# A change to a kernel

A Trainium2 kernel in Tile. Each change is traced through the code before it is run; then its result is given, and at the end why.

## The inputs

From the reference program:

~~~python
D_MODEL = 1024
BATCH = 1
SEQ = 512
DEPTH = 2
N_MIXERS = 2
N_NSA_LAYERS = (DEPTH + 1) // 2
N_RG_LAYERS = DEPTH // 2
EPS = 1e-6
NSA_HEADS = 16
NSA_GROUPS = 4
NSA_HPG = NSA_HEADS // NSA_GROUPS
HEAD_DIM = 64
CMP_STRIDE = 16
CMP_BLOCK = 2 * CMP_STRIDE
CMP_HIDDEN = 256
SEL_BLOCK = 64
SEL_TOP_N = 8
WINDOW = 512
Q_BLOCK = 128
N_BRANCH = 3
Q_DIM = NSA_HEADS * HEAD_DIM
KV_DIM = NSA_GROUPS * HEAD_DIM
NSA_IN = Q_DIM + 6 * KV_DIM + N_BRANCH * NSA_HEADS
RNN_WIDTH = 1408
RNN_BLOCKS = 16
RNN_BLOCK_W = RNN_WIDTH // RNN_BLOCKS
CONV_WIDTH = 4
RG_C = 8.0
FFN_HIDDEN = ((8 * D_MODEL // 3 + 255) // 256) * 256
kernel_name = "hybrid_nsa_rglru_block"
_drawn_inputs = setup_inputs
def setup_inputs(seed: int = 0) -> dict:
    key = jax.random.key(seed)
    ks = jax.random.split(key, 24)
    nrm = lambda k, shape, s: jax.random.normal(k, shape, jnp.float32) * s
    D, NN, NR = D_MODEL, N_NSA_LAYERS, N_RG_LAYERS
    a0 = jax.random.uniform(ks[20], (NR, RNN_WIDTH), jnp.float32, 0.9, 0.999)
    s0 = a0 ** (1.0 / RG_C)
    return {
        "x": nrm(ks[0], (BATCH, SEQ, D), 1.0),
        "c": nrm(ks[1], (BATCH, D), 1.0),
        "ada_w": nrm(ks[2], (DEPTH, D, 6 * D), 0.5 * D ** -0.5),
        "ada_b": nrm(ks[3], (DEPTH, 6 * D), 0.02),
        "norm1_g": 1.0 + nrm(ks[4], (DEPTH, D), 0.1),
        "norm2_g": 1.0 + nrm(ks[5], (DEPTH, D), 0.1),
        "nsa_w_in": nrm(ks[6], (NN, D, NSA_IN), D ** -0.5),
        "nsa_w_out": nrm(ks[7], (NN, Q_DIM, D), Q_DIM ** -0.5),
        "nsa_cmp_pos": nrm(ks[8], (NN, 2, CMP_BLOCK, HEAD_DIM), 0.1),
        "nsa_cmp_w1": nrm(ks[9], (NN, 2, CMP_BLOCK * HEAD_DIM, CMP_HIDDEN), (CMP_BLOCK * HEAD_DIM) ** -0.5),
        "nsa_cmp_w2": nrm(ks[10], (NN, 2, CMP_HIDDEN, HEAD_DIM), CMP_HIDDEN ** -0.5),
        "nsa_q_gain": 1.0 + nrm(ks[11], (NN, HEAD_DIM), 0.1),
        "nsa_k_gain": 1.0 + nrm(ks[12], (NN, N_BRANCH, HEAD_DIM), 0.1),
        "rg_w_in": nrm(ks[13], (NR, D, 2 * RNN_WIDTH), D ** -0.5),
        "rg_conv_w": nrm(ks[14], (NR, CONV_WIDTH, RNN_WIDTH), CONV_WIDTH ** -0.5),
        "rg_conv_b": nrm(ks[15], (NR, RNN_WIDTH), 0.02),
        "rg_w_a": nrm(ks[16], (NR, RNN_BLOCKS, RNN_BLOCK_W, RNN_BLOCK_W), RNN_BLOCK_W ** -0.5),
        "rg_b_a": nrm(ks[17], (NR, RNN_BLOCKS, RNN_BLOCK_W), 0.02),
        "rg_w_x": nrm(ks[18], (NR, RNN_BLOCKS, RNN_BLOCK_W, RNN_BLOCK_W), RNN_BLOCK_W ** -0.5),
        "rg_b_x": nrm(ks[19], (NR, RNN_BLOCKS, RNN_BLOCK_W), 0.02),
        "rg_lam": jnp.log(s0) - jnp.log1p(-s0),
        "rg_w_out": nrm(ks[21], (NR, RNN_WIDTH, D), RNN_WIDTH ** -0.5),
        "ffn_w_in": nrm(ks[22], (DEPTH, D, 2 * FFN_HIDDEN), D ** -0.5),
        "ffn_w_out": nrm(ks[23], (DEPTH, FFN_HIDDEN, D), FFN_HIDDEN ** -0.5),
    }
def setup_inputs(seed=0):
    import zlib
    import numpy as np
    out = dict(_drawn_inputs(seed))
    spreads = {}
    factors = {'nsa_cmp_pos': 5.393,
     'nsa_q_gain': 8.0,
     'nsa_k_gain': 8.0,
     'rg_conv_b': 2.905,
     'rg_b_a': 58.665,
     'rg_b_x': 23.326}
    for name, (base, spread) in spreads.items():
        noise = np.random.default_rng([zlib.crc32(name.encode()), seed]).standard_normal(out[name].shape)
        drawn = base * np.exp(spread * noise) if base else spread * noise
        out[name] = __import__('jax').numpy.asarray(drawn.astype(out[name].dtype))
    for name, factor in factors.items():
        out[name] = (out[name] * factor).astype(out[name].dtype)
    return out
~~~

## The kernel

This version passes the check below. Parts that the changes do not touch are left out, as marked.

~~~python
import numpy as np
from contextlib import ExitStack, contextmanager
from functools import partial
import concourse.bass as bass
import concourse.tile as tile
from concourse import mybir
F32 = mybir.dt.float32
F32R = mybir.dt.float32r
BF16 = mybir.dt.bfloat16
AF = mybir.ActivationFunctionType
OP = mybir.AluOpType
AX = mybir.AxisListType.X
PSUM = bass.MemoryType.PSUM
D = 1024
S = 512
KT = D // 128
NT = S // 128
ALL = slice(0, S)
HALVES = (slice(0, S // 2), slice(S // 2, S))
EPS = 1e-6
NEG = -1e30
GROUPS = 4
HPG = 4
HD = 64
NCMP = S // 16 - 1
RW = 1408
RT = RW // 128
BW = 88
FH = 2816
HT = FH // 128
def rg_order():
    order, edge = [], []
    for j in range(RT):
        ch = list(range(128 * j, 128 * j + 128))
        p, q = -(128 * j) % BW, (128 * j + 128) % BW
        edge.append((p, q))
        if j % 2 == 0:
            left, full, right = ch[:p], ch[p:128 - q], ch[128 - q:]
            ch = right + full[:64 - q] + left + full[64 - q:]
        order += ch
    return np.array(order), edge
RG_ORDER, RG_EDGE = rg_order()
def gate_sources(j):
    if j % 2:
        return [[(j, 0, 128)], [(j - 1, 0, 64), (j + 1, 64, 64)]]
    return [[(k, 0, 128)] for k in (j - 1, j, j + 1) if 0 <= k < RT]
VEC = {}
def _vec_layout():
    o = 0
    for name, n in (("ada_b", 96), ("n1", 16), ("n2", 16), ("cw", 44), ("cb", 11),
                    ("ba", 11), ("bx", 11), ("lam", 11), ("qg", 1), ("kg", 3), ("pos", 32)):
        VEC[name] = o
        o += n
    return o
NVEC = _vec_layout()
def step(name):
    def wrap(f):
        def run(self, *a, **k):
            with self.pri(name):
                return f(self, *a, **k)
        return run
    return wrap
class Split:
    def __init__(self, parts):
        self.parts = parts
    def __getitem__(self, s):
        for c, hi, lo in self.parts:
            if c.start <= s.start and s.stop <= c.stop:
                t = slice(s.start - c.start, s.stop - c.start)
                return hi[:, t], lo[:, t]
        raise IndexError(s)
class Build:
    def __init__(self, ctx, tc, ins, out):
        self.ctx, self.tc, self.nc = ctx, tc, tc.nc
        self.ins, self.out = ins, out
        pool = lambda name, **k: ctx.enter_context(tc.tile_pool(name=name, bufs=1, **k))
        self.const = pool("const")
        self.big = pool("big")
        self.wp = pool("wp")
        self.wk = pool("wk")
        self.ps = pool("ps", space=PSUM)
        self.rot = 0
    hold = None
    per_chunk = 1
    PRIORITY = {
        "ada1": -140, "ada2": -20, "ck": -60, "cmp": -60, "comb": 90, "exp": -170, "fill": -6, "first2": -40,
        "first4": -20, "gates": -60, "gproj": -25, "idle": -40, "krms": -20, "kt": 60, "late": 30, "lo": -300, "max": 20,
        "mod1": -100, "mod2": 40, "mod3": -66, "nsc1": -41, "nsc2": -40, "pres3": -20, "psplit": 10, "pv": 15,
        "q": -9, "qk": -33, "qr": 20, "res": 140, "scale": 60, "scan": -300, "turn": -8, "up": -100, "ws2": -20, "tsum": -40, "hsplit": -30
    }
    phase = 0
    @contextmanager
    def pri(self, name):
        off = self.PRIORITY.get(f"{name}{self.phase}", self.PRIORITY.get(name, 0))
        self.tc.cur_priority -= off
        yield
        self.tc.cur_priority += off
    SLOTS = {"A": 24, "B": 28, "K": 8, "T": 9}
    KW = 1056
    def slot(self, tag, dt=F32, name=None, w=512):
        t = self.big.tile([128, self.KW if tag == "K" else 512], dt, name=name or f"slot{tag}", tag=tag,
                          bufs=self.SLOTS[tag])
        return t[:, :w]
    def pair(self, dt=F32, name=None):
        t = self.slot("K", dt, name, 1024)
        return t[:, :512], t[:, 512:]
    BANKS = {"mm": 1, "sc": 3, "tr": 3, "pv": 1}
    ROT = ["mm", "sc", "tr", "sc", "tr", "sc", "tr", "pv"]
    TAGS = ["tr", "tr", "tr", "pv", "mm", "sc", "sc", "sc"]
    def bank(self, tag=None):
        if tag is None:
            tag = self.ROT[self.rot % 8]
            self.rot += 1
        return self.ps.tile([128, 512], F32, name="bank_" + tag, tag=tag, bufs=self.BANKS[tag])
    def setup(self):
# ... lines 116 to 118 left out
        for n in range(KT):
            self.x.append(self.slot("A", name="x"))
            nc.sync.dma_start(self.x[n], self.ins["x"][:, n])
            if n >= KT - 2:
                self.early.append(self.raw(self.ins["ada_w"][0, KT * (n - KT + 2)], D, True))
        self.vec = c.tile([128, NVEC], F32, name="vec")
        nc.sync.dma_start(self.vec, self.ins["vec"])
        self.ones = c.tile([128, 128], F32, name="ones")
        nc.vector.memset(self.ones, 1.0)
        self.cond = c.tile([128, D], F32, name="cond")
        b = [self.bank("sc") for _ in range(2)]
        self.idle_bank = self.bank("mm")
        nc.scalar.activation(self.cond[:, 0:1], self.ones[:, 0:1], AF.Silu)
        self.warm(8, self.ones)
        for h in range(2):
            nc.tensor.matmul(b[h], self.ones[:1], row[:, 512 * h:512 * h + 512], start=True, stop=True)
        for h in range(2):
            nc.scalar.activation(self.cond[:, 512 * h:512 * h + 512], b[h], AF.Silu)
        self.mhalf = c.tile([128, 16], F32, name="mhalf")
        nc.vector.memset(self.mhalf, -0.5)
        self.ident = c.tile([128, 128], F32, name="ident")
# ... lines 140 to 142 left out
        self.identb = c.tile([128, 128], BF16, name="identb")
        nc.vector.tensor_copy(self.identb, self.ident)
        z = self.slot("T")
        nc.vector.memset(z, 0.0)
# ... lines 147 to 152 left out
        m = self.mask = c.tile([128, 640], BF16, name="mask")
# ... lines 154 to 158 left out
        self.valid = c.tile([128, 1], F32, name="valid")
# ... lines 160 to 162 left out
    def warm(self, n, src):
        for _ in range(n):
            self.nc.tensor.matmul(self.idle_bank[:, :128], self.ones, src[:, :128], start=True, stop=True)
    def load_x(self, behind):
        self.x = []
        for n in range(KT):
            self.x.append(self.slot("A", name="x"))
            d = self.nc.sync.dma_start(self.x[n], self.ins["x"][:, n])
            self.after(d.ins, behind.ins.name)
    def v(self, name, i, n=1):
        return self.vec[:, VEC[name] + i:VEC[name] + i + n]
    def raw(self, src, w, wide=False):
        t = self.slot("K", name="adaw", w=1024) if wide else self.wp.tile([128, 1024], F32, name="wraw", bufs=4)
        d = self.nc.sync.dma_start(t[:src.shape[0], :w], src)
        if self.hold is not None:
            self.after(d.ins, self.hold.ins.name)
        return t
    def behind(self):
        for l, m, n in self.todo[:self.per_chunk]:
            self.todo.pop(0)
            with self.pri("ada"):
                self.ada(l, m, n, self.behind_on)
    def chunk(self, src, w, how="av"):
# ... lines 186 to 188 left out
        for c in (slice(0, cut), slice(cut, w)):
            n = c.stop - c.start
            hi = self.wp.tile([128, 512], F32R, name="whi", bufs=6)[:, :n]
            lo = self.wp.tile([128, 512], F32R, name="wlo", bufs=6)[:, :n]
            with self.pri("ws"):
                self.split(r[:, c], hi, lo, how)
            parts.append((c, hi, lo))
        self.behind()
        return Split(parts)
    def split(self, full, hi, lo, how="av"):
        nc = self.nc
        if how[0] == "a":
            nc.scalar.activation(hi, full, AF.Copy)
        elif how[0] == "v":
            nc.vector.tensor_copy(hi, full)
        else:
            nc.gpsimd.tensor_scalar(hi, full, 1.0, 1.0, op0=OP.mult, op1=OP.mult)
        e = nc.vector if how[1] == "v" else nc.gpsimd
        e.tensor_tensor(lo, full, hi.bitcast(F32), op=OP.subtract)
    def mm3(self, out, w, x, first, last, **k):
        mm = partial(self.nc.tensor.matmul, **k)
        a = mm(out, w[0], x[0], start=first, stop=False)
        mm(out, w[0], x[1], start=False, stop=False)
        return a, mm(out, w[1], x[0], start=False, stop=last)
    def ada(self, l, m, n, engine, w=None):
        nc = self.nc
        if (l, m) not in self.mod:
            self.mod[l, m] = self.const.tile([128, KT], F32, name=f"mod{l}{m}")
        mod = self.mod[l, m][:, n:n + 1]
        if w is None:
            w = self.raw(self.ins["ada_w"][l, KT * m + n], D)
        done = engine.scalar_tensor_tensor(w, w, 1.0, self.cond, op0=OP.mult, op1=OP.mult, accum_out=mod)
        engine.tensor_tensor(mod, mod, self.v("ada_b", 48 * l + KT * m + n), op=OP.add)
        return done
    def rsqrt(self, v, n):
        r = self.wk.tile([128, 16], F32, name="rs_r", bufs=4)[:, :n]
        self.nc.gpsimd.tensor_tensor(r, v, self.mhalf[:, :n], op=OP.pow)
        return r
    def sq_add(self, n, engine, cs=ALL, apart=(KT - 1,)):
# ... lines 228 to 230 left out
        if n == 0:
            self.sq[cs.start] = [t]
            if cs is ALL:
                self.sq[HALVES[1].start] = [t[:, HALVES[1]]]
        elif n in apart:
# ... lines 236 to 240 left out
    def norm_scale(self, cs=ALL, behind=None, warm=None):
# ... lines 242 to 244 left out
        R = self.bank()
        p = R[:, w:w + nt] if w < 512 else self.bank()[:, :nt]
        parts = self.sq[cs.start]
        for i, t in enumerate(parts):
            for j in range(nt):
                nc.tensor.matmul(p[:, j:j + 1], t[:, 128 * j:128 * j + 128], self.ones[:, 0:1],
                                 start=i == j == 0, stop=t is parts[-1] and j == nt - 1,
                                 skip_group_check=True)
        v = self.wk.tile([128, NT], F32, name="nv", bufs=2)[:, :nt]
        m = nc.vector.tensor_scalar(v, p, 1.0 / D, EPS, op0=OP.mult, op1=OP.add)
        if behind is not None:
            self.after(m.ins, behind.ins.name)
        r = self.rsqrt(v, nt)
        dg = self.slot("T")[:, :w].rearrange("p (a b) -> p a b", a=nt)
        d = nc.vector.tensor_tensor(dg, self.ident[:, None, :].to_broadcast([128, nt, 128]),
                                    r[:, :, None].to_broadcast([128, nt, 128]), op=OP.mult)
        if warm:
            self.after(d.ins, warm[0].ins.name)
            self.warm(warm[1], parts[-1])
        m = nc.tensor.matmul(R[:, :w], self.ones, dg.rearrange("p a b -> p (a b)"), start=True, stop=True)
        if warm:
            with self.pri("idle"):
                self.warm(warm[2], dg.rearrange("p a b -> p (a b)"))
        return R[:, :w]
    def hh_tile(self, n, R, A, B, cs=ALL, to=None, t=None):
        nc = self.nc
        if t is None:
            t = self.slot("T")[:, cs]
        d = nc.vector.tensor_tensor(t, self.x[n][:, cs], R, op=OP.mult)
        if n == 0:
            self.first_hh = d
        nc.scalar.activation(t, t, AF.Identity, bias=B[:, n:n + 1], scale=A[:, n:n + 1])
        hi, lo = to or (self.slot("A", F32R, "hh"), self.slot("A", F32R, "hh"))
        self.split(t, hi[:, cs], lo[:, cs])
        return hi, lo
    @step("mod")
    def modulate(self, l, which, cs, R=None):
        if cs.start == 0:
            self.hh = [None] * KT
        if R is None:
            R = self.norm_scale(cs)
        A = self.make_A(l, which)
        keep = None
        if (l, which) in self.BLOCKWISE:
            keep = [self.slot("B", name="xb") for _ in range(KT // 2)]
            self.kept[cs.start] = keep
        for n in range(KT):
            t = keep and keep[n % 4][:, 256 * (n // 4):256 * (n // 4) + 256]
            self.hh[n] = self.hh_tile(n, R, A, self.mod[l, 0 if which == 1 else 3], cs, self.hh[n], t)
    BLOCKWISE = ((0, 2), (1, 2))
    PLAIN = (3, 3)
# ... lines 296 to 316 left out
    def ffn_blocks(self, l, last):
# ... lines 318 to 326 left out
        def weight(full):
            hi = self.wp.tile([128, 512], F32R, name="whi", bufs=6)
            lo = self.wp.tile([128, 512], F32R, name="wlo", bufs=6)
            with self.pri("ws"):
                self.split(full, hi, lo)
            return hi, lo
        def load(j):
            p = J[j] = Pair()
            v, g = self.raw(src[j], 1024), self.raw(src[HT + j], 1024)
            p.a11, p.a12, p.a21, p.a22 = v[:, :512], v[:, 512:], g[:, :512], g[:, 512:]
            p.s1, p.s2, p.s4 = (self.slot("B", name="ws") for _ in range(3))
            with self.pri("wsum"):
                nc.vector.tensor_tensor(p.s1, p.a21, p.a22, op=OP.add)
                nc.vector.tensor_tensor(p.s2, p.s1, p.a11, op=OP.subtract)
                nc.vector.tensor_tensor(p.a21, p.a11, p.a21, op=OP.subtract)
                nc.vector.tensor_tensor(p.s4, p.a12, p.s2, op=OP.subtract)
            if j % 2 and l == 0:
                self.behind()
        def product(i, full, out, first=False, last=False):
            w = weight(full)
            for k in range(KT // 2):
                s = slice(128 * k, 128 * k + 128)
                self.mm3(out, (w[0][:, s], w[1][:, s]), self.right[i][k], first and k == 0,
                         last and k == KT // 2 - 1, skip_group_check=True)
        def run(i, j):
            p = J[j]
            if i == 1:
                p.ab = self.bank()
                product(1, p.a11, p.ab[:, a_], first=True)
                p.st = self.slot("T", name="st")
                nc.scalar.activation(p.st[:, a_], p.ab[:, a_], AF.Copy)
# ... lines 358 to 362 left out
            elif i == 5:
                p.c = self.bank()[:, a_]
                product(5, p.s1, p.c, first=True)
                p.s = self.slot("T", name="s")
                nc.scalar.activation(p.s[:, a_], p.c, AF.Copy)
# ... lines 368 to 370 left out
            elif i == 3:
                product(3, p.s4, p.c, last=True)
            elif i == 7:
                product(7, p.a21, p.ab[:, a_])
# ... lines 375 to 378 left out
            elif i == 4:
                product(4, p.a22, p.ab[:, a_], last=True)
                nc.vector.tensor_tensor(p.f[:, a_], p.f[:, a_], p.ab[:, a_], op=OP.mult)
                h.append(p.f)
# ... lines 383 to 390 left out
        for t, w in more:
            plain[t] = self.bank()
            w = w or self.chunk(src[t], 1024)
            for k in range(KT):
# ... lines 395 to 415 left out
        for j in range(HT):
            if j < 8:
                t = self.pair(F32R, "h")
            else:
                t = [self.slot("B" if j < HT - 1 else "T", F32R, "h") for _ in range(2)]
            with self.pri("hsplit"):
                self.split(h[j], *t)
            h[j] = t
        self.project_out(self.ins["ffn_out"][l], h, self.mod[l, 5], None if last else (1, 1), 2)
    def flush(self, *upto):
        while any(t[:2] in upto for t in self.todo):
            self.behind()
    @step("first")
    def first(self, src, ts):
        w = [self.chunk(src[t], 1024) for t in ts]
        p = [self.bank() for _ in w]
        for cs in HALVES:
            for k in range(KT):
                x = [t[:, cs] for t in self.hh[k]]
                for i in range(len(w)):
                    self.mm3(p[i][:, cs], w[i][128 * k:128 * k + 128], x, k == 0, k == KT - 1,
                             skip_group_check=True)
        return p
    def make_A(self, l, which, cols=slice(0, 8)):
        A = self.A.get((l, which))
        if A is None:
            A = self.A[l, which] = self.const.tile([128, 8], F32, name=f"A{l}{which}")
        o = VEC["n1" if which == 1 else "n2"] + 8 * l
        m = 1 if which == 1 else 4
        self.nc.vector.scalar_tensor_tensor(A[:, cols], self.mod[l, m][:, cols], 1.0,
                                            self.vec[:, o:o + 8][:, cols], op0=OP.add, op1=OP.mult)
        return A
    def residual(self, n, psum, gate, cs=ALL):
        x = self.x[n][:, cs]
        self.nc.vector.scalar_tensor_tensor(x, psum[:, cs], gate[:, n:n + 1], x, op0=OP.mult, op1=OP.add)
    def ffn(self, l, last):
# ... lines 452 to 460 left out
        for j in range(HT):
            p = []
            for t in (j, HT + j):
                if t not in early:
                    w = self.chunk(src[t], 1024)
                    early[t] = self.bank()
                    for k in range(KT):
                        self.mm3(early[t], w[128 * k:128 * k + 128], self.hh[k], k == 0, k == KT - 1)
# ... lines 469 to 476 left out
    def project_out(self, src, h, gate, then, ahead=1):
        K = len(h)
        step = 1 if K > 16 else 2
        for n0 in [0] + list(range(ahead, KT - step)) + [KT - step]:
            ns = range(n0, n0 + (step if n0 == KT - step else 1 if n0 else ahead))
            b = [self.bank() for _ in ns]
            w = {}
            self.per_chunk = 1 if n0 > 1 or K > 16 else 0
            for cs in HALVES if len(b) == KT - n0 and then is not None else (ALL,):
                order = [(n, k) for n in ns for k in range(K)] if n0 else [(n, k) for k in range(K) for n in ns]
                for n, k in order:
# ... lines 488 to 493 left out
                    self.mm3(p[:, cs], w[n, k // 8][o:o + 128], [t[:, cs] for t in h[k]],
                             k == 0, k == K - 1, skip_group_check=True)
                    if k < K - 1:
                        continue
                    with self.pri("pres"):
                        self.residual(n, p, gate, cs)
                    if then is None:
                        self.nc.sync.dma_start(self.out[n][:, cs], self.x[n][:, cs])
                    else:
                        self.sq_add(n, self.nc.gpsimd, cs)
                if cs is not ALL and then is not None:
                    if cs.start == 0:
                        self.flush(*{1: ((1, 1), (1, 0)), 2: ((1, 4), (1, 3))}[then[1]])
                    self.modulate(*then, cs)
    def nsa(self):
# ... lines 509 to 512 left out
        R = self.norm_scale(behind=first, warm=(last, 6, 0))
        with tc.tile_pool(name="nsa", bufs=1) as np_:
            self.np_ = np_
            self.V, self.qs, self.oT, self.cells, self.ends = {}, {}, {}, [], []
            self.gates = np_.tile([128, NT, 48], F32, name="gates")
            self.qg = np_.tile([128, 1], F32, name="qg")
            nc.vector.tensor_scalar(self.qg, self.v("qg", 0), HD ** -0.5, None, op0=OP.mult)
            hh = self.hh = []
            cb = [self.bank(t) for t in self.TAGS[:4]]
            wb = [self.bank(t) for t in self.TAGS[4:]]
            for k in range(KT):
                for m in (0, 1) if k else ():
                    d = self.ada(0, m, k, nc.vector, self.raw(self.ins["ada_w"][0, KT * m + k], D, True))
                    if k == 1:
                        self.after(d.ins, self.first_hh.ins.name)
                A = self.make_A(0, 1, slice(k, k + 1))
                hh.append(self.hh_tile(k, R, A, self.mod[0, 0]))
# ... lines 530 to 560 left out
            for g in range(1, GROUPS - 1):
                q.append(self.queries(g, ("pv", "mm") if g % 2 else ("sc", "sc")))
                if g == 1:
                    self.compressed_keys(ck)
                self.query_tiles(g - 1, q[g - 1])
            self.late = {1: lambda: q.append(self.queries(3, ("pv", "mm"))),
                         0: lambda: self.query_tiles(2, q[2]),
                         3: lambda: self.query_tiles(3, q[3])}
# ... lines 569 to 571 left out
    def after(self, later, earlier):
        self.tc.add_manual_dep(later, earlier, mybir.DependencyInfo(
            mybir.DependencyClass.NoSync, mybir.DependencyReason.DATA), reason="order")
    @step("krms")
    def key_rms(self, banks):
        nc = self.nc
        ss = self.wk.tile([128, NT, GROUPS], F32, name="kss")
        for i in range(NT):
            t = self.slot("T")
            nc.scalar.activation(t[:, :256], banks[i], AF.Square)
            nc.vector.tensor_reduce(ss[:, i], t[:, :256].rearrange("p (g d) -> p g d", g=GROUPS),
                                    axis=AX, op=OP.add)
        v = self.wk.tile([128, 16], F32, name="kv", bufs=4)[:, :16]
        nc.vector.tensor_scalar(v, ss.rearrange("p a b -> p (a b)"), 1.0 / HD, EPS,
                                op0=OP.mult, op1=OP.add)
        return self.rsqrt(v, 16).rearrange("p (a b) -> p a b", a=NT)
    def key_norm(self, banks, r):
        nc = self.nc
        kn = []
        for i in range(NT):
            t = self.slot("T", name="kn")
            nc.vector.tensor_tensor(
                t.rearrange("p (g e d) -> p g e d", g=GROUPS, e=2),
                banks[i].rearrange("p (g d) -> p g d", g=GROUPS)[:, :, None, :]
                .to_broadcast([128, GROUPS, 2, HD]),
                r[:, i, :, None, None].to_broadcast([128, GROUPS, 2, HD]), op=OP.mult)
            kn.append(t)
        return kn
    def values(self, banks, br):
        nc = self.nc
        for i in range(NT):
            V = self.V[br, i] = self.slot("B", F32R, "V").rearrange("p (g d) -> p g d", g=GROUPS)
            src = banks[i].rearrange("p (g d) -> p g d", g=GROUPS)
            nc.scalar.activation(V[:, :, 0:HD], src, AF.Copy)
            nc.vector.tensor_tensor(V[:, :, HD:], src, V[:, :, 0:HD].bitcast(F32), op=OP.subtract)
    @step("kt")
    def key_tiles(self, kn, br):
        for g in range(GROUPS):
            p = self.bank("tr")
            for i in range(NT):
                col = 3 - i if br == "w" else i
                self.nc.tensor.transpose(p[:, 128 * col:128 * col + 128],
                                         kn[i][:, 128 * g:128 * g + 128], self.ident)
            self.keys(g, slice(0, 512) if br == "w" else slice(544, 1056), p, 2 if br == "w" else 1)
    def keys(self, g, cols, psum, gi):
        nc = self.nc
        gain = self.v("kg", gi)
        hi, lo = (t[:, cols] for t in self.K[g])
        nc.scalar.activation(hi, psum, AF.Copy, scale=gain)
        nc.vector.scalar_tensor_tensor(lo, psum, gain, hi.bitcast(F32), op0=OP.mult, op1=OP.subtract)
    def blocks(self, kv, ct, engine):
# ... lines 623 to 629 left out
        for gt in range(2):
            src = ct[gt].rearrange("p (c r) -> p r c", r=16)
            for gp in range(2):
                ph = slice(64 * gp, 64 * gp + 64)
                for jp in range(2):
                    for q in range(4):
                        r0 = 8 * (q % 2) + jp
                        dst = fs[q][64 * jp:64 * jp + 64, :, 2 * gt + gp, :NCMP]
                        full = src[ph, r0:r0 + 7:2, q // 2:q // 2 + NCMP]
                        if engine is nc.scalar:
                            nc.scalar.activation(dst, full, AF.Copy)
                        else:
# ... lines 642 to 644 left out
    def compress(self, kv, flat):
        nc = self.nc
        b = self.bank("tr")
        for c in range(4):
            w = self.raw(self.ins["cmp_w1"][kv, c], 1024)
            for j in range(4):
                for m in range(2):
                    nc.tensor.matmul(b[:, 128 * m:128 * m + 128],
                                     w[:, 256 * j + 128 * m:256 * j + 128 * m + 128],
                                     flat[c][:, j].rearrange("p g c -> p (g c)"),
                                     start=c == j == m == 0, stop=c == j == 3 and m == 1,
                                     skip_group_check=True)
        bias = self.wk.tile([128, 2], F32, name="cb", bufs=2)
        hid = self.slot("T")[:, :256].rearrange("p (m c) -> p m c", m=2)
# ... lines 659 to 662 left out
    def compressed(self, kv, hid):
        nc = self.nc
        if kv == 0:
            self.cw2 = self.slot("T", name="cw2")[:, :256].rearrange("p (a b c) -> p a b c", a=2, b=2)
            nc.sync.dma_start(self.cw2, self.ins["cmp_w2"])
        o = self.bank("tr")
        for m in range(2):
            nc.tensor.matmul(o[:, :HD], hid[:, m], self.cw2[:, kv, m], start=m == 0, stop=m == 1)
        t = self.slot("T")
        if kv == 0:
            ss = self.wk.tile([128, 1], F32, name="css", bufs=1)
            nc.scalar.activation(t[:, :HD], o[:, :HD], AF.Square, accum_out=ss)
            v = self.wk.tile([128, 1], F32, name="cv", bufs=1)
# ... lines 676 to 681 left out
        V = V2[0:32]
# ... lines 683 to 690 left out
    def compressed_keys(self, kn):
        p = self.bank("tr")
        self.nc.tensor.transpose(p[:, :128], kn, self.ident)
        for g in range(GROUPS):
            self.keys(g, slice(512, 544), p[:, 32 * g:32 * g + 32], 0)
    def sel(self, half, tags):
        nc = self.nc
        nb = [self.bank(t) for t in tags]
        for k in range(KT):
            if k % 2 == 0:
                w = self.chunk(self.ins["nsa_ws"][half, k // 2], 560, "ag")
            c = slice(280 * (k % 2), 280 * (k % 2) + 280)
            for i in range(NT):
                s = slice(128 * i, 128 * i + 128)
                self.mm3(nb[i][:, :280], (self.hh[k][0][:, s], self.hh[k][1][:, s]),
                         w[c], k == 0, k == KT - 1)
        for i in range(NT):
            nc.scalar.activation(self.gates[:, i, 24 * half:24 * half + 24], nb[i][:, 256:280], AF.Sigmoid)
        return nb
    @step("q")
    def queries(self, g, tags):
        qb = [self.bank(t) for t in tags]
        for k in range(KT):
            if k % 4 == 0:
                w = self.chunk(self.ins["nsa_wq"][g, k // 4], 1024, "av")
            cs = slice(256 * (k % 4), 256 * (k % 4) + 256)
            for i in range(NT):
                s = slice(128 * i, 128 * i + 128)
                self.mm3(qb[i // 2][:, 256 * (i % 2):256 * (i % 2) + 256],
                         (self.hh[k][0][:, s], self.hh[k][1][:, s]), w[cs], k == 0 and i % 2 == 0,
                         k == KT - 1 and i % 2 == 1, skip_group_check=True)
        return [self.query_rms(b) for b in qb]
    @step("qr")
    def query_rms(self, b):
        nc = self.nc
        ss = self.wk.tile([128, 2, HPG], F32, name="qss", bufs=1)
        t = self.slot("T")
        nc.scalar.activation(t, b, AF.Square)
        nc.vector.tensor_reduce(ss, t.rearrange("p (i h d) -> p i h d", i=2, h=HPG), axis=AX, op=OP.add)
        v = self.wk.tile([128, 16], F32, name="kv", bufs=4)[:, :8]
        nc.vector.tensor_scalar(v, ss.rearrange("p a b -> p (a b)"), 1.0 / HD, EPS,
                                op0=OP.mult, op1=OP.add)
        return b, self.rsqrt(v, 8).rearrange("p (a b) -> p a b", a=2)
    def query_norm(self, b, r):
        t = self.slot("T", name="qn")
        self.nc.vector.tensor_tensor(t.rearrange("p (i h d) -> p i h d", i=2, h=HPG),
                                     b.rearrange("p (i h d) -> p i h d", i=2, h=HPG),
                                     r[:, :, :, None].to_broadcast([128, 2, HPG, HD]), op=OP.mult)
        return t
    def query_tiles(self, g, qn):
        nc = self.nc
        for j, t in enumerate([self.query_norm(*b) for b in qn]):
            p = self.bank("tr")
            for a in range(4):
                nc.tensor.transpose(p[:, 128 * a:128 * a + 128], t[:, 128 * a:128 * a + 128], self.ident)
            for i in range(2):
                q = self.slot("B", F32R, "qs").rearrange("p (h t) -> p h t", h=HPG)
                pv = p[:, 256 * i:256 * i + 256].rearrange("p (a t) -> p a t", a=2)
                for e in range(2):
                    here, there = slice(64 * e, 64 * e + 64), slice(64 - 64 * e, 128 - 64 * e)
                    nc.scalar.activation(q[here, e::2], pv[here], AF.Copy, scale=self.qg[here])
                    nc.vector.scalar_tensor_tensor(q[there, e::2], pv[here], self.qg[here],
                                                   q[here, e::2].bitcast(F32), op0=OP.mult, op1=OP.subtract)
                self.qs[g, 2 * j + i] = q
    ORDER = (3, 0, 2, 1)
    ORDER_LAST = (0, 1, 3, 2)
    LEAD = 3
    def items(self):
        for g in range(GROUPS):
            for i in self.ORDER if g < GROUPS - 1 else self.ORDER_LAST:
                parts = [[("c", "s", "w")], [("c", "w"), ("s",)], [("c", "w"), ("s",)], [("c",), ("w",), ("s",)]][i]
                for x, brs in enumerate(parts):
                    yield g, i, brs, x == 0, x == len(parts) - 1
    def attention(self):
        items = list(self.items())
        P, fill = {}, []
        o = None
        ahead = 0
        for t, (g, i, brs, first, last) in enumerate(items):
            while ahead < min(t + self.LEAD + 1, len(items)):
                wait = self.room(*items[ahead][1:3])
                if wait is None:
                    break
                P[ahead] = self.softmax(*items[ahead][:3], wait)
                if ahead in self.late:
                    with self.pri("late"):
                        self.late[ahead]()
                ahead += 1
            if first and 2 * g not in self.oT:
                tag = "A" if g == 0 else "B"
                for a in range(2):
                    self.oT[2 * g + a] = [self.slot(tag, F32R, "oT") for _ in range(2)]
            if first:
                o = self.bank("pv")
            self.weigh(g, i, brs, P.pop(t), o, first, last)
            if last:
                with self.pri("comb"):
                    self.combine(g, i, o)
                if i == self.ORDER[-1]:
                    if g == 1:
                        self.load_x(self.ends[-3])
                    if 0 < g < GROUPS - 1:
                        fill.append(self.w_out(g - 1))
                if g == GROUPS - 1 and i == self.ORDER_LAST[1]:
                    fill.append(self.w_out_last(HALVES[0]))
            if fill and (t % 3 == 0 or g == GROUPS - 1):
                with self.pri("fill"):
                    for _ in fill[0]:
                        break
                    else:
                        fill.pop(0)
        for f in fill:
            for _ in f:
                pass
        while self.todo:
            self.behind()
        R = self.norm_scale(HALVES[0])
        for _ in self.w_out_last(HALVES[1]):
            pass
        self.modulate(0, 2, HALVES[0], R)
        self.modulate(0, 2, HALVES[1])
    def combine(self, g, i, o):
        nc = self.nc
        ov = o.rearrange("p (a e t) -> p a e t", a=2, e=2)
        tf = self.slot("T").rearrange("p (x a t) -> p x a t", x=2, a=2)
        tmp, ful = tf[:, 0], tf[:, 1]
        for e in range(2):
            here, there = slice(64 * e, 64 * e + 64), slice(64 - 64 * e, 128 - 64 * e)
            nc.scalar.activation(tmp[here], ov[there, :, e], AF.Copy)
            nc.vector.tensor_tensor(ful[here], ov[here, :, e], tmp[here], op=OP.add)
        for a in range(2):
            ts = slice(128 * i, 128 * i + 128)
            with self.pri("lo"):
                self.split(ful[:, a], self.oT[2 * g + a][0][:, ts], self.oT[2 * g + a][1][:, ts], "ag")
    def softmax(self, g, i, brs, behind):
        nc, mm = self.nc, self.nc.tensor.matmul
        q = self.qs[g, i]
        L = 128 * (i + 1)
        nb = len(brs)
        nm, sm, r = (self.np_.tile([128, 12], F32, name=x, tag=x, bufs=6)[:, :HPG * nb]
                     .rearrange("p (h b) -> p h b", h=HPG) for x in ("nm", "sm", "rr"))
        P, cell = {}, {}
        pc = None
        if "c" in brs:
            wide = self.np_.tile([128, 7, 32], F32, name="pc", bufs=2)
            nc.gpsimd.memset(wide[:, HPG:], 0.0)
            pc = wide[:, :HPG]
        per = 512 // L
        kh, kl = self.K[g]
        ks = {1: {"s": slice(544, 544 + L), "w": slice(512 - L, 512), "c": slice(512, 544)}[brs[0]],
              2: slice(512 - L, 544), 3: slice(384, 672)}[nb]
        n = ks.stop - ks.start
        cols = {1: {brs[0]: slice(0, n)}, 2: {"w": slice(0, L), "c": slice(L, L + 32)},
                3: {"w": slice(0, 128), "c": slice(128, 160), "s": slice(160, 288)}}[nb]
        if nb == 3:
            masks = [(slice(0, 288), 0)]
        elif nb == 2:
            masks = [(slice(0, 288), 288)] if i == 1 else [(slice(L, L + 32), 576), (slice(0, 128), 0)]
        elif brs == ("c",):
            masks = []
        else:
            masks = [(slice(L - 128, L) if brs == ("s",) else slice(0, 128), 0)]
        banks = []
        for h in range(HPG):
            bank = banks[0][0] if brs == ("c",) and h else self.bank("sc")
            b = bank[:, 32 * h:32 * h + 32] if brs == ("c",) else bank[:, :n]
            one = brs == ("c",)
            with self.pri("qk"):
                m = mm(b, q[:, h], kh[:, ks], start=h == 0 or not one, stop=False, skip_group_check=one)
                if behind:
                    self.after(m.ins, self.ends[behind - 1].ins.name)
                mm(b, q[:, h], kl[:, ks], start=False, stop=False, skip_group_check=one)
                for x, (c, at) in enumerate(masks):
                    mm(b[:, c], self.identb, self.mask[:, at:at + c.stop - c.start], start=False,
                       stop=x == len(masks) - 1)
            banks.append((bank, b))
            if not one:
                self.exps(h, b, cols, brs, P, cell, pc, nm, sm, L)
        if brs == ("c",):
            mm(bank[:, :128], self.identb, self.mask[:, None, 608:640].to_broadcast([128, HPG, 32]),
               start=False, stop=True, skip_group_check=True)
            for h, (_, b) in enumerate(banks):
                self.exps(h, b, cols, brs, P, cell, pc, nm, sm, L)
        gates = self.gates[:, i, 12 * g:12 * g + 12].rearrange("p (h b) -> p h b", h=HPG)
        gates = gates[:, :, {("c",): slice(0, 1), ("s",): slice(1, 2), ("w",): slice(2, 3),
                             ("c", "w"): slice(0, 3, 2), ("c", "s", "w"): slice(0, 3)}[brs]]
        with self.pri("scale"):
            nc.vector.reciprocal(r, sm)
            nc.vector.tensor_tensor(r, r, gates, op=OP.mult)
            for x, br in enumerate(brs):
                if br == "c":
                    rc = r[:, :, x:x + 1]
                    if i == 0:
                        nc.vector.tensor_scalar(rc, rc, self.valid, None, op0=OP.mult)
                    nc.gpsimd.tensor_tensor(pc, pc, rc.to_broadcast([128, HPG, 32]), op=OP.mult)
                else:
                    for h in range(HPG):
                        nc.gpsimd.tensor_scalar(P[br, h], P[br, h], r[:, h, x:x + 1], 1.0,
                                                op0=OP.mult, op1=OP.mult)
        if pc is not None:
            for h in range(HPG):
                P["c", h] = wide[:, h:h + 4].rearrange("p a b -> p (a b)")
        return P
    def exps(self, h, b, cols, brs, P, cell, pc, nm, sm, L):
        nc = self.nc
        for x, br in enumerate(brs):
            if br == "c":
                dst = pc[:, h]
            else:
                y = L * (h % (512 // L))
                if y == 0:
                    cell[br] = self.slot("A", name="p")
                dst = cell[br][:, y:y + L]
            P[br, h] = dst
            with self.pri("max"):
                nc.vector.tensor_reduce(nm[:, h, x:x + 1], b[:, cols[br]] if len(brs) > 1 else b, axis=AX,
                                        op=OP.max, negate=True)
            with self.pri("exp"):
                nc.scalar.activation(dst, b[:, cols[br]] if len(brs) > 1 else b, AF.Exp, bias=nm[:, h, x:x + 1],
                                     accum_out=sm[:, h, x:x + 1])
    def room(self, i, brs):
        cells = (len(brs) - ("c" in brs)) * -(-HPG // (512 // (128 * (i + 1))))
        t = len(self.cells) - 1
        cap = 16 if t < 15 else 12
        held = cells
        while t >= 0 and held + self.cells[t] <= cap:
            held += self.cells[t]
            t -= 1
        if t >= len(self.ends):
            return None
        self.cells.append(cells)
        return t + 1
    def weigh(self, g, i, brs, P, o, first, last):
        nc, mm = self.nc, self.nc.tensor.matmul
        units = []
        for br in brs:
            if br == "c":
                units.append((32, [P[br, h] for h in range(HPG)], self.V["c", 0]))
            else:
                for j in range(i + 1):
                    units.append((128, [P[br, h][:, 128 * j:128 * j + 128] for h in range(HPG)],
                                  self.V[br, i - j if br == "w" else j]))
        for u, (n, srcs, V) in enumerate(units):
            with self.pri("turn"):
                t = self.bank("tr")
                for h in range(HPG):
                    nc.tensor.transpose(t[:, 128 * h:128 * h + 128], srcs[h], self.ident)
            ph = self.slot("T", F32R, "ph")
            if n == 32:
                with self.pri("psplit"):
                    nc.scalar.activation(ph, t, AF.Copy)
                    nc.vector.tensor_tensor(ph[32:64], t[:32], ph[:32].bitcast(F32), op=OP.subtract)
                with self.pri("pv"):
                    end = mm(o, V[:, g], ph, start=first and u == 0, stop=last and u == len(units) - 1)
                continue
            pl = self.slot("T", F32R, "pl")
            with self.pri("psplit"):
                self.split(t, ph, pl)
            with self.pri("pv"):
                mm(o, V[:, g], ph, start=first and u == 0, stop=False)
                end = mm(o, V[:, g], pl, start=False, stop=last and u == len(units) - 1)
        self.ends.append(end)
    def w_out(self, part):
        k0, kn = ((0, 4), (4, 2))[part]
        per = 8 // kn
        for n0 in range(0, KT, per):
# ... lines 957 to 960 left out
            for n in range(n0, n0 + per):
                b = self.bank("mm")
                for k in range(kn):
                    o = 128 * (kn * (n - n0) + k)
                    self.mm3(b, w[o:o + 128], self.oT[k0 + k], k == 0, k == kn - 1)
                with self.pri("res"):
                    self.residual(n, b, self.mod[0, 2])
    def w_out_last(self, cs):
        if cs.start == 0:
            self.wl = [self.chunk(self.ins["nsa_wo"][6 + c], 1024) for c in range(2)]
        for n in range(KT):
            if n % 2 == 0:
                yield
            b = self.bank("mm" if cs.start == 0 else None)
            for k in range(2):
                o = 128 * (2 * (n % 4) + k)
                self.mm3(b[:, cs], self.wl[n // 4][o:o + 128], [t[:, cs] for t in self.oT[6 + k]], k == 0, k == 1)
            self.residual(n, b, self.mod[0, 2], cs)
            self.sq_add(n, self.nc.gpsimd, cs, range(2, KT))
    def rg_prepare(self):
# ... lines 981 to 1000 left out
        self.sp_neg = c.tile([128, RT], F32, name="sp_neg")
        self.sp_pos = c.tile([128, RT], F32, name="sp_pos")
        nc.vector.tensor_scalar(self.sp_neg, e, -8.0, None, op0=OP.mult)
        nc.vector.tensor_scalar(self.sp_pos, e, 8.0, None, op0=OP.mult)
    def rg(self):
# ... lines 1006 to 1009 left out
        def project(t):
            if t in early:
                return early[t]
            w = self.chunk(src[t], 1024)
            b = self.bank()
            for k in range(KT):
                s = slice(128 * k, 128 * k + 128)
                self.mm3(b, w[s], self.hh[k], k == 0, k == KT - 1)
            return b
        u, us, edge, r, vv = {}, {}, {}, {}, {}
        def conv(j):
            b = project(RT + j)
            up = self.slot("T")
            with self.pri("up"):
                nc.scalar.activation(up, b, AF.Copy)
            u[j] = self.slot("B", name="u")
# ... lines 1026 to 1041 left out
        def gates(j):
# ... lines 1043 to 1048 left out
            for gt in range(2):
                b = self.bank()
                for x, u2 in enumerate(xs):
                    s = slice(128 * (gt * n + x), 128 * (gt * n + x) + 128)
# ... lines 1053 to 1058 left out
            nc.gpsimd.tensor_tensor(u[j], u[j], ig, op=OP.mult)
            if j < 8 and j % 2 == 0:
                vv[j], vv[j + 1] = self.pair(name="vv")
            elif j >= 8:
# ... lines 1063 to 1065 left out
        for j in range(RT):
            conv(j)
            while done < RT and (j == RT - 1 or min(done + 1, RT - 1) < j):
                with self.pri("gates"):
                    end = gates(done)
                done += 1
        self.per_chunk = 1
        with self.pri("gproj"):
            gb = [project(j) for j in range(8)]
        self.per_chunk = 0
        for j in range(RT):
            e = nc.scalar.activation(r[j], r[j], AF.Exp, scale=self.sp_neg[:, j:j + 1])
            self.after(e.ins, end.ins.name)
            t = self.slot("T")
            nc.scalar.activation(t, r[j], AF.Square)
            nc.vector.scalar_tensor_tensor(vv[j], t, 1.0, vv[j], op0=OP.add, op1=OP.mult)
        end = e
        for j in range(RT):
            e = nc.scalar.activation(vv[j], vv[j], AF.Sqrt)
            self.after(e.ins, end.ins.name)
            with self.pri("scan"):
                nc.vector.tensor_tensor(vv[j], vv[j], u[j], op=OP.mult)
                nc.vector.tensor_tensor_scan(vv[j], r[j], vv[j], 0.0, op0=OP.mult, op1=OP.add)
        end = e
        y = []
        for j in range(RT):
            b = gb[j] if j < 8 else project(j)
            g = self.slot("B", name="g")
            e = nc.scalar.activation(g, b, AF.Gelu_apprx_tanh)
            self.after(e.ins, end.ins.name)
            nc.vector.tensor_tensor(g, g, vv[j], op=OP.mult)
            hi = self.slot("B", F32R, "yh")
# ... lines 1098 to 1102 left out
    def run(self):
        self.A = {}
        self.todo = []
        self.sq = {}
        self.setup()
        self.nsa()
        self.phase = 2
        self.ffn_blocks(0, False)
        self.phase = 3
        self.rg()
        self.phase = 4
        self.ffn_blocks(1, True)
def body(tc, ins, out):
    with ExitStack() as ctx:
        Build(ctx, tc, ins, out).run()
def tiles(w):
    K, N = w.shape
    return np.ascontiguousarray(w.reshape(K // 128, 128, N // 128, 128).transpose(2, 1, 0, 3)
                                .reshape(N // 128, 128, K))
def rows(w, per):
    K, N = w.shape
    return np.ascontiguousarray(w.reshape(K // 128 // per, per, 128, N).transpose(0, 2, 1, 3)
                                .reshape(K // 128 // per, 128, per * N))
def cols(v):
    return v.reshape(-1, 128).T
# ... lines 1128 to 1157 left out
    big = []
# ... lines 1159 to 1172 left out
def kernel(**inputs):
# ... lines 1174 to 1177 left out
    ins = {k: nc.dram_tensor(f"in_{k}", v.shape, mybir.dt.from_np(v.dtype), kind="ExternalInput").ap()
           for k, v in arrays.items()}
    out = nc.dram_tensor("out_0", (KT, 128, S), F32, kind="ExternalOutput").ap()
    with tile.TileContext(nc) as tc:
        body(tc, ins, out)
    r = run_bass_kernel_spmd(nc, [{f"in_{k}": v for k, v in arrays.items()}], core_ids=[0])
# ... lines 1184 to 1186 left out
~~~

## The check

Each version is built for the chip and then run in the instruction-level simulator with its race detector on. The run must end, and the outputs must be finite and agree with the reference within bounds. A version can fail by a data race, a semaphore race, a deadlock, NaN or inf, wrong values, a read of memory that it has not written, or a refusal by the build. The simulator fills memory that was never written with NaN and refuses most reads of bytes that still belong to an earlier tile. Tile gives a tile its slot at its first write; tiles of one tag take their slots in the order in which the code first writes them, while other ready work may be reordered; a deadlock over slots is found when the kernel is built.

## Change 1, to the kernel above

~~~diff
--- before.py
+++ after.py
@@ -765,12 +765,14 @@
         items = list(self.items())
         P, fill = {}, []
         o = None
+        self.spare = None
         ahead = 0
         for t, (g, i, brs, first, last) in enumerate(items):
             while ahead < min(t + self.LEAD + 1, len(items)):
                 wait = self.room(*items[ahead][1:3])
                 if wait is None:
                     break
+                self.nitem = ahead
                 P[ahead] = self.softmax(*items[ahead][:3], wait)
                 if ahead in self.late:
                     with self.pri("late"):
@@ -822,6 +824,13 @@
             ts = slice(128 * i, 128 * i + 128)
             with self.pri("lo"):
                 self.split(ful[:, a], self.oT[2 * g + a][0][:, ts], self.oT[2 * g + a][1][:, ts], "ag")
+    keep = {1: 3, 2: 1, 3: 1, 4: 2}
+    def unread(self, n, behind):
+        if self.spare is None:
+            self.spare = self.bank("mm")
+        for _ in range(n):
+            d = self.nc.tensor.matmul(self.spare, self.identb, self.mask[:, :512], start=True, stop=True)
+            self.after(d.ins, behind.ins.name)
     def softmax(self, g, i, brs, behind):
         nc, mm = self.nc, self.nc.tensor.matmul
         q = self.qs[g, i]
@@ -855,6 +864,9 @@
             bank = banks[0][0] if brs == ("c",) and h else self.bank("sc")
             b = bank[:, 32 * h:32 * h + 32] if brs == ("c",) else bank[:, :n]
             one = brs == ("c",)
+            if banks and h >= self.keep.get(self.nitem, HPG):
+                with self.pri("qk"):
+                    self.unread(2, m)
             with self.pri("qk"):
                 m = mm(b, q[:, h], kh[:, ks], start=h == 0 or not one, stop=False, skip_group_check=one)
                 if behind:
~~~

### Trace

1. Hunks in order.
 - Hunk 1, `attention`: sets `self.spare = None` before the loop, and `self.nitem = ahead` before each `softmax`.
 - Hunk 2: adds `keep = {1: 3, 2: 1, 3: 1, 4: 2}` and `unread`. The latter takes one PSUM tile with `self.bank("mm")` once, keeps it in `self.spare`, and writes it by identity matmuls of `self.mask[:, :512]`, each tied by a NoSync edge to a score matmul.
 - Hunk 3, `softmax`: before head h's score matmul, `unread(2, m)` runs when `h >= keep.get(nitem, 4)`. Tags touched: `mm` (1 buffer), alongside `sc` (3).

2. Are the operands legal and written? `identb` is [128,128] BF16 and `mask` is [128,640] BF16. The output is [128,512] F32, one 2 KiB bank, which agrees with the Trainium skill's limit of one bank per matmul. `banks` is non-empty only for h >= 1, so `m` is already bound. Both constants are used by the existing mask matmuls. Nothing reads `spare`, and `start=True` overwrites. No fault here.

3. Which items call it? With `ORDER = (3, 0, 2, 1)`, group 0 gives: item 0 = (i=3, c), 1 = (3, w), 2 = (3, s), 3 = (0, c s w), 4 = (2, c w), 5 = (2, s). Item 0 takes the default 4, so nothing. Item 1 calls at h=3; items 2 and 3 at h=1,2,3; item 4 at h=2,3. Total 9 calls, 18 matmuls, all on one tile. Its first write is in item 1 and its last in item 4.

4. Who else takes `mm` in that span? `self.late` has `1: lambda: q.append(self.queries(3, ("pv", "mm")))`, called right after item 1's softmax. Its `qb[1]` is a second `mm` tile, first written after `spare`'s first write and before `spare`'s last write in code order. `BANKS` gives `"mm": 1`. So `qb[1]` gets its slot only after `spare` is released, and release needs all of `spare`'s accessors, item 4's included.

5. Is that by itself a deadlock? Not necessarily: other ready work may be reordered, so the matmuls of items 2 to 4 could be placed ahead of `queries(3)`. The question is whether item 4's score matmuls can run while `queries(3)` is held.

6. Items 2 and 3 first. Item 2's heads need `sc` banks, freed by `exps`. `exps` writes cells from tag A. A has 24 slots. `hh_tile` in `nsa` is called without `to`, so 8 tiles times hi and lo occupy 16 A slots. `queries(3)` reads every `self.hh[k]`, and for each k the i=2,3 matmuls write `qb[1]`. With `qb[1]` held, no hh tile can finish its readers, so 16 slots stay taken and at most 8 are available to cells.

7. Cells: item 1 has L=512, `512 // L` = 1, so 4 cells. Item 2 likewise 4, total 8. Item 3 has L=128 and needs one cell each for s and w at h=0, total 10. `room` permits this (10 <= 16, returns 0), but tag A has no slot left.

8. Could item 1's cells be freed instead? Their readers are the transposes in `weigh(1)`, into `self.bank("tr")`. At t=0 the loop runs ahead 0..3 before `weigh(0)`, and `late[3]` calls `query_tiles(3, q[3])` there. Its `tr` tiles are first written earlier in tag order, and they need `query_norm` of `queries(3)`'s banks. So `weigh` cannot get its `tr` banks first. This exit is closed as well.

9. Does item 4 need item 3's exps? Item 3 writes `sc` banks h0..h3, item 4 then h0, h1, h2. With 3 banks, even item 3's h=3 needs one of its h=0..2 banks released, hence both cells, since each head's `exps` writes both. Item 4's first `unread` follows `m` of h=1, which needs at least two of item 3's four banks released. So it does.

10. The cycle: `qb[1]` waits for `spare`'s release; `spare` waits for item 4's h=1 score matmul; that waits for item 3's `exps`; those wait for an A slot; A waits for hh or item 1's cells, both of which wait for `queries(3)`, which waits for `qb[1]`. The omitted part of `nsa` could only take more A slots, not free hh before `queries(3)`, since `queries` is printed and reads them all.

11. Remaining places: later `mm` users (`w_out` and `w_out_last` among them) come after `spare`'s last write and add nothing. The previous `mm` holder, `queries(1)`, is consumed by `query_tiles(1)` before attention.

12. Weighing: values and operands are harmless. The slot cycle holds in every order the scheduler could choose, and slot deadlocks are found at build, ahead of any run. The forecast is a deadlock.

Verdict before the run: it deadlocks (chance of passing: 4 in 100).

### Result

The version deadlocked.

~~~text
DeadlockException: Deadlock detected!
Tile pc_2225 (needed by I-2226, InstMemset from kernel.py::845) is waiting for a slot of tag 'pc' (without tag= or offset=, a tile's tag is its name) of pool 'nsa' (bufs=2); all of that tag's slots are held by pc_1827, pc_2112.
Tile bank_mm_1925 (needed by I-1946, InstMatmult from kernel.py::210) is waiting for a slot of tag 'mm' of pool 'ps' (bufs=1); all of that tag's slots are held by bank_mm_1909.
Tile bank_sc_2150 (needed by I-2153, InstMatmult from kernel.py::871) is waiting for a slot of tag 'sc' of pool 'ps' (bufs=3); all of that tag's slots are held by bank_sc_2114, bank_sc_2126, bank_sc_2138.
Tile p_2120 (needed by I-2122, InstActivation from kernel.py::921) is waiting for a slot of tag 'A' of pool 'big' (bufs=24); all of that tag's slots are held by hh_233, hh_234, hh_283, hh_284, hh_333, hh_334, hh_383, hh_384, hh_433, hh_434, hh_483, hh_484, hh_533, hh_534, hh_583, hh_584, p_1891, p_1898, p_1905, p_1915, p_2073, p_2082, p_2091, p_2100.
If the tiles on a line above must be live at the same time, raise bufs= for their tag or give some of them another tag.
  line 1193, in kernel: with tile.TileContext(nc) as tc:
~~~

## Why change 1 failed

Another version passed the same check. Against the failing version:

~~~diff
--- before.py
+++ after.py
@@ -765,7 +765,6 @@
         items = list(self.items())
         P, fill = {}, []
         o = None
-        self.spare = None
         ahead = 0
         for t, (g, i, brs, first, last) in enumerate(items):
             while ahead < min(t + self.LEAD + 1, len(items)):
@@ -826,10 +825,9 @@
                 self.split(ful[:, a], self.oT[2 * g + a][0][:, ts], self.oT[2 * g + a][1][:, ts], "ag")
     keep = {1: 3, 2: 1, 3: 1, 4: 2}
     def unread(self, n, behind):
-        if self.spare is None:
-            self.spare = self.bank("mm")
+        spare = self.bank("tr")
         for _ in range(n):
-            d = self.nc.tensor.matmul(self.spare, self.identb, self.mask[:, :512], start=True, stop=True)
+            d = self.nc.tensor.matmul(spare, self.identb, self.mask[:, :512], start=True, stop=True)
             self.after(d.ins, behind.ins.name)
     def softmax(self, g, i, brs, behind):
         nc, mm = self.nc, self.nc.tensor.matmul
~~~

`unread` takes `self.spare = self.bank("mm")` once, during item 1, and writes that same tile until item 4. `BANKS` gives `"mm": 1`. `late[1]` issues `queries(3, ("pv", "mm"))` between those writes, so `bank_mm_1925` (I-1946, a matmul of `mm3`, numbered between the cells of item 1 and item 2) is its `qb[1]`, behind `bank_mm_1909`, the spare.

The ring then closes. `queries` reads every `self.hh[k]`, so 16 hh slots stay held. Items 1 and 2 hold four cells each, and 16 + 8 = 24 fills tag A. Item 3's first cell, `p_2120`, cannot start its Exp, so item 3's heads 0 to 2 hold the three `sc` banks and `bank_sc_2150` waits. Item 4's score matmuls lie behind those banks, and the spare's last writes lie behind them through `self.after`. Freeing the cells needs `weigh`, whose `tr` tiles follow those of `query_tiles(3, q[3])`. `pc_2225` waits on the same stall, behind `pc_1827` and `pc_2112`.

The deciding rule comes from the code and the message: a `bufs=1` slot passes on only after its holder's last access.

The repair's `spare = self.bank("tr")` makes one tile per call, with both writes inside that call. Nothing later holds it and `mm` stays free for `queries(3)`. This cures the cycle. In the original kernel no spare existed, so `queries(3)` met no such holder.

On a chip. The build stops while the instructions are being ordered, so no program exists and nothing reaches a chip.

The trace in hindsight. Steps 4 to 10 decided it, and the message confirms the ring. Recounted: calls 1 + 3 + 3 + 2 = 9, hence 18 matmuls; cells 4 + 4 + 2 = 10 for items 1 to 3, with `room` returning 0; item 4's h=1 is the sixth `sc` tile from item 3's h=0, so at least three of the five before it must be released.

The message settles the doubt about tag A: 16 hh tiles and 8 `p` tiles, with `p_2120` waiting. Step 10's remark on the omitted part of `nsa` rested on left-out lines, and the printed holders bear it out.

The trace did not name the `pc` wait; it is a further consequence of the stall, since score matmuls do not use `pc`. No second fault was named.

To carry over. When a change keeps one PSUM tile alive across several calls in a one-buffer tag, list every other tile of that tag first written between its first and last write, and check whether the last write depends, through other full tags, on work that needs the later tile.
